# A change to a kernel

A Trainium2 kernel in raw Bass. Each change is traced through the code before it is run; then its result is given, and at the end why.

## The inputs

From the reference program:

~~~python
D_MODEL = 1024
BATCH = 1
SEQ = 1024
DEPTH = 2
N_MIXERS = 2
N_LAYERS_A = (DEPTH + 1) // 2
N_LAYERS_B = DEPTH // 2
CHUNK = 64
EPS = 1e-6
GDN_HEADS = 8
GDN_DK = 128
GDN_DV = 128
GDN_CONV = 4
GDN_QK = GDN_HEADS * GDN_DK
GDN_V = GDN_HEADS * GDN_DV
GDN_QKV = 2 * GDN_QK + GDN_V
GDN_IN = 2 * GDN_QK + 2 * GDN_V + 2 * GDN_HEADS
GLA_HEADS = 4
GLA_DK = D_MODEL // 2 // GLA_HEADS
GLA_DV = D_MODEL // GLA_HEADS
GLA_GATE_RANK = 16
GLA_TAU = 16.0
GLA_K = GLA_HEADS * GLA_DK
GLA_V = GLA_HEADS * GLA_DV
GLA_IN = 2 * GLA_K + 2 * GLA_V + GLA_GATE_RANK
D_FF = 2816
FFN_CONV = 3
kernel_name = "hybrid_gdn_gla_convglu_sandwich"
_drawn_inputs = setup_inputs
def setup_inputs(seed: int = 0) -> dict:
    key = jax.random.key(seed)
    ks = jax.random.split(key, 20)
    f32 = jnp.float32
    nrm = lambda k, shape, scale: jax.random.normal(k, shape, f32) * scale
    gain = lambda k, shape: 1.0 + 0.05 * jax.random.normal(k, shape, f32)
    dt = jnp.exp(jax.random.uniform(ks[4], (N_LAYERS_A, GDN_HEADS), f32,
                                    np.log(1e-3), np.log(1e-1)))
    return {
        "x": jax.random.normal(ks[0], (BATCH, SEQ, D_MODEL), f32),
        "gdn_w_in": nrm(ks[1], (N_LAYERS_A, D_MODEL, GDN_IN), D_MODEL ** -0.5),
        "gdn_conv_w": nrm(ks[2], (N_LAYERS_A, GDN_CONV, GDN_QKV), GDN_CONV ** -0.5),
        "gdn_a_log": jnp.log(jax.random.uniform(ks[3], (N_LAYERS_A, GDN_HEADS), f32, 1.0, 16.0)),
        "gdn_dt_bias": dt + jnp.log(-jnp.expm1(-dt)),
        "gdn_o_norm": gain(ks[5], (N_LAYERS_A, GDN_DV)),
        "gdn_w_out": nrm(ks[6], (N_LAYERS_A, GDN_V, D_MODEL), GDN_V ** -0.5),
        "gla_w_in": nrm(ks[7], (N_LAYERS_B, D_MODEL, GLA_IN), D_MODEL ** -0.5),
        "gla_w_gate_up": nrm(ks[8], (N_LAYERS_B, GLA_GATE_RANK, GLA_K), GLA_GATE_RANK ** -0.5),
        "gla_gate_bias": nrm(ks[9], (N_LAYERS_B, GLA_K), 0.1),
        "gla_o_norm": gain(ks[10], (N_LAYERS_B, GLA_DV)),
        "gla_w_out": nrm(ks[11], (N_LAYERS_B, GLA_V, D_MODEL), GLA_V ** -0.5),
        "mix_pre_norm": gain(ks[12], (DEPTH, D_MODEL)),
        "mix_post_norm": gain(ks[13], (DEPTH, D_MODEL)),
        "ffn_pre_norm": gain(ks[14], (DEPTH, D_MODEL)),
        "ffn_post_norm": gain(ks[15], (DEPTH, D_MODEL)),
        "ffn_w_up": nrm(ks[16], (DEPTH, D_MODEL, 2 * D_FF), D_MODEL ** -0.5),
        "ffn_conv_w": nrm(ks[17], (DEPTH, FFN_CONV, 2 * D_FF), FFN_CONV ** -0.5),
        "ffn_w_down": nrm(ks[18], (DEPTH, D_FF, D_MODEL), D_FF ** -0.5),
    }
def setup_inputs(seed=0):
    import zlib
    import numpy as np
    out = dict(_drawn_inputs(seed))
    spreads = {}
    factors = {}
    for name, (base, spread) in spreads.items():
        noise = np.random.default_rng([zlib.crc32(name.encode()), seed]).standard_normal(out[name].shape)
        drawn = base * np.exp(spread * noise) if base else spread * noise
        out[name] = __import__('jax').numpy.asarray(drawn.astype(out[name].dtype))
    for name, factor in factors.items():
        out[name] = (out[name] * factor).astype(out[name].dtype)
    return out
~~~

## The kernel

This version passes the check below. Parts that the changes do not touch are left out, as marked.

~~~python
from contextlib import ExitStack
import concourse.bass as bass
from concourse import mybir
P = 128
T = 1024
D = 1024
KT = D // P
NT = T // P
HALF = 512
EPS = 1e-6
F32 = mybir.dt.float32
F32R = mybir.dt.float32r
ACT = mybir.ActivationFunctionType
ALU = mybir.AluOpType
AX_X = mybir.AxisListType.X
# ... lines 16 to 30 left out
    def sem(name):
        made.append(ctx.enter_context(nc.semaphore(tag + name)))
        return made[-1]
# ... lines 34 to 44 left out
def ffn(nc, ctx, layer, w_up, conv_w, w_down, x_hi, x_lo, acc):
    sb, ps = buffers(nc, ctx)
    n_ = f"f{layer}_"
    sem = semaphores(nc, ctx, n_)
# ... lines 49 to 64 left out
    s_silu = sem("gate_activated")
# ... lines 66 to 81 left out
    def sync(sp):
# ... lines 83 to 91 left out
        def body(g):
# ... lines 93 to 102 left out
    def gpsimd(pool):
        def split(g, c):
            pool.wait_ge(s_hi, 6 * g + c + 1)
            k = slot(c)
            pool.tensor_tensor(w_lo[k][:, :], raw[k][:, :], w_hi[k][:, :].bitcast(F32), ALU.subtract) \
                .then_inc(s_lo, 1)
        def body(g):
# ... lines 110 to 112 left out
    def scalar(act):
        def high(g, c):
            act.wait_ge(s_raw[slot(c)], 16 * turn(g, c) + 16)
            if isinstance(g, int):
                if c >= RING:
                    act.wait_ge(s_up, c - RING + 1)
            elif c in (3, 4):
                act.wait_ge(s_bank, 2 * NT * g)
            else:
                act.wait_ge(s_up, 4 * g + (0, 1, 2, None, None, 3)[c])
            act.activation(w_hi[slot(c)][:, :], raw[slot(c)][:, :], ACT.Copy).then_inc(s_hi, 1)
        def silu(g, j):
            act.wait_ge(s_conv, 4 * g + 2 * j + 1)
            act.activation(gate[:, :], gate[:, :], ACT.Silu).then_inc(s_silu, 1)
# ... lines 127 to 133 left out
        def body(g):
# ... lines 135 to 152 left out
    def add_down(dve, g, start, stop):
        for b in range(start, stop):
            dve.wait_ge(s_bank, 2 * NT * g + b + 1)
            part = acc[:, b // 2, (b % 2) * HALF:(b % 2 + 1) * HALF]
            dve.tensor_tensor(part, down_ps[b % 4][:, :], part, ALU.add).then_inc(s_free, 1)
    def add_tile(dve, c, s):
        for half in range(2):
            dve.wait_ge(s_bank, 2 * NT * (GROUPS - 1) + 2 * c + half + 1)
            part = acc[:, bass.ds(c, 1), half * HALF:(half + 1) * HALF].rearrange("p a d -> p (a d)")
            dve.tensor_tensor(part, down_ps[2 * s + half][:, :], part, ALU.add).then_inc(s_free, 1)
    def vector(dve):
        def conv(g, k, out, down=None):
# ... lines 165 to 176 left out
            dve.scalar_tensor_tensor(out=out[:, 2:T], in0=src[:, 0:T - 2], scalar=w[:, 0, 0:1],
                                     in1=out[:, 2:T], op0=ALU.mult, op1=ALU.add).then_inc(s_conv, 1)
        def hidden(g, j, down=None):
# ... lines 180 to 183 left out
            dve.wait_ge(s_silu, 2 * g + j + 1)
# ... lines 185 to 194 left out
        def body(g):
# ... lines 196 to 219 left out
    def tensor(pe):
# ... lines 221 to 235 left out
        def body(g):
# ... lines 237 to 249 left out
def token_pass(nc, tag, consts, x_in, x_out, post_gain, pre_gain, x_hi, x_lo, acc=None, lead=None,
               mixed=None, w_out=None):
    ident, eps = consts["ident"], consts["eps"]
    ctx = ExitStack()
    with ctx:
        sb, ps = buffers(nc, ctx)
        n_ = tag + "_"
        sem = semaphores(nc, ctx, n_)
# ... lines 258 to 362 left out
        def _(act):
# ... lines 364 to 368 left out
            def m_deviation(i, s):
# ... lines 370 to 377 left out
                act.activation(std[s][:, 0:1], ss[s][:, 0:1], ACT.Sqrt, scale=1.0 / D,
                               bias=eps[:, 0:1]).then_inc(s_mstd, 1)
            def x_deviation(i, s):
# ... lines 381 to 386 left out
                act.activation(std[1 - s][:, 1:2], ss[1 - s][:, 1:2], ACT.Sqrt, scale=1.0 / D,
                               bias=eps[:, 0:1]).then_inc(s_xstd, 1)
# ... lines 389 to 413 left out
        def split_weight(engine, kt):
            engine.wait_ge(s_whi, kt + 1)
            engine.tensor_tensor(w_lo[:, kt, :], w_raw[kt % 4][:, :], w_hi[:, kt, :].bitcast(F32),
                                 ALU.subtract).then_inc(s_wlo[kt % 2], 1)
        def mixed_low(engine, i, s):
            engine.wait_ge(s_ohi, i * 2 + s + 1)
            engine.tensor_tensor(o_lo[s][:, :, :], o_raw[s][:, :, :], o_hi[s][:, :, :].bitcast(F32),
                                 ALU.subtract).then_inc(s_olo, 1)
        @block.gpsimd
        def _(pool):
            def step(i, s, lags):
# ... lines 425 to 428 left out
                if post_gain is not None and 0 in lags:
                    pool.wait_ge(s_post, i * 2 + s + 1)
                    pool.wait_ge(s_xin[s], 16 * i + 16)
                    pool.tensor_tensor(xn[s][:, :], xn[s][:, :], xt[s][:, :], ALU.add).then_inc(s_xn, 1)
# ... lines 433 to 439 left out
        def _(dve):
            def step(i, s, lags):
# ... lines 442 to 460 left out
                if 2 in lags:
                    at = bass.ds((i * 2 + s - 2) * P, P)
                    dve.wait_ge(s_xhi, i * 2 + s - 1)
                    dve.tensor_tensor(x_lo[:, :, at], turned[s][:, :, :], x_hi[:, :, at].bitcast(F32),
                                      ALU.subtract).then_inc(s_free, 1)
# ... lines 466 to 477 left out
        def _(pe):
# ... lines 479 to 488 left out
            def product(s, half, kt):
# ... lines 490 to 515 left out
def constants(nc, ctx):
# ... lines 517 to 520 left out
    eps = sb("eps", [P, 1])
# ... lines 522 to 548 left out
def first_pass(nc, consts, x_in, pre_gain, x_hi, x_lo):
    ident, eps = consts["ident"], consts["eps"]
    ctx = ExitStack()
    with ctx:
        sb, ps = buffers(nc, ctx)
        sem = semaphores(nc, ctx, "first_")
# ... lines 555 to 579 left out
        def _(act):
            def deviation(c):
# ... lines 582 to 586 left out
                act.activation(std[:, c:c + 1], ss[:, c:c + 1], ACT.Sqrt, scale=1.0 / D,
                               bias=eps[:, 0:1]).then_inc(s_std, 1)
            def high(c):
                act.wait_ge(s_turn, c + 1)
                act.activation(x_hi[:, :, c * P:(c + 1) * P], turned[c % RINGS][:, :, :], ACT.Copy).then_inc(s_hi, 1)
# ... lines 592 to 598 left out
        def _(dve):
# ... lines 600 to 609 left out
            def low(c):
                at = slice(c * P, (c + 1) * P)
                dve.wait_ge(s_hi, c + 1)
                dve.tensor_tensor(x_lo[:, :, at], turned[c % RINGS][:, :, :], x_hi[:, :, at].bitcast(F32),
                                  ALU.subtract).then_inc(s_lo, 1)
# ... lines 615 to 632 left out
GATE_KINDS = 6
G_LOG, G_BETA, G_CUM, G_CUM_EXP, G_TO_END, G_CHUNK = range(GATE_KINDS)
B = 16
# ... lines 636 to 645 left out
def wide(column, n=P):
    return column.unsqueeze(2).to_broadcast([P, column.shape[1], n])
def each(mask, n=NT):
    return mask.unsqueeze(1).to_broadcast([mask.shape[0], n, mask.shape[1]])
def gdn(nc, consts, w_in, w_gates, conv_w, a_log, dt_bias, o_gain, x_hi, x_lo, mixed, cum_rows):
    ident, upper, ones, eps = consts["ident"], consts["upper"], consts["ones"], consts["eps"]
    ctx = ExitStack()
    with ctx:
        sb, ps = buffers(nc, ctx)
        sem = semaphores(nc, ctx, "g_")
# ... lines 656 to 662 left out
        qT, kT, vT = (sb(f"g_{x}T", [P, T]) for x in "qkv")
# ... lines 664 to 669 left out
        decay = chunks("decay")
        from_start = chunks("fromstart")
# ... lines 672 to 679 left out
        columns = sb("g_columns", [P, T])
        cumT = sb("g_cumT", [H * NT, P])
        wTn = chunks("wTn")
        qdT = chunks("qdT")
# ... lines 684 to 688 left out
        hg = sb("g_hg", [P, GATE_KINDS, NT])
# ... lines 690 to 698 left out
        ssk, stdk, rsk, ssq, stdq, rq = (sb(f"g_{x}", [P, NT]) for x in ("ssk", "stdk", "rsk", "ssq", "stdq", "rq"))
# ... lines 700 to 713 left out
        pm = ps("g_pm", [P, T])
# ... lines 715 to 721 left out
        def by_chunk(x, at=0):
            return x[:, at:at + T].rearrange("p (c t) -> p c t", c=NT)
# ... lines 724 to 731 left out
        s_set = sem("pads_set")
        s_a = sem("projection_half_done")
        s_u = sem("projection_half_evicted")
        s_conv, s_silu = sem("conv_done"), sem("conv_activated")
# ... lines 736 to 741 stand in the diff
        s_kk, s_at = sem("key_products_done"), sem("coupling_matrix_made")
        s_near, s_back, s_first = sem("near_blocks_copied"), sem("near_inverse_turned"), sem("near_inverse_spread")
        s_qtok, s_qsq = sem("queries_by_token_in_psum"), sem("query_squares_made")
        s_qss, s_qstd = sem("query_squares_summed"), sem("query_norms_made")
        s_ct, s_m1p, s_m1 = sem("coupling_made"), sem("coupling_product_done"), sem("coupling_product_copied")
        s_x, s_t = sem("join_products_done"), sem("blocks_joined")
        s_g, s_ap = sem("query_key_products_done"), sem("query_key_products_decayed")
        s_vtok, s_vb = sem("values_by_token_in_psum"), sem("values_scaled")
        s_kb, s_kn = sem("keys_decayed_from_start"), sem("keys_decayed_to_end")
        s_qd = sem("queries_decayed")
# ... lines 752 to 758 left out
        def peeled(h):
            return isinstance(h, int) and h == 0
        def final(h):
            return isinstance(h, int) and h == H - 1
# ... lines 763 to 769 left out
        def heads(engine, body, after):
            body(0)
            with engine.Fori(1, H - 1) as h:
                body(h)
            body(H - 1)
            after(H)
        @block.sync
        def _(sp):
# ... lines 778 to 788 left out
            sp.dma_start(rate[:, :], a_log.partition_broadcast(P)).then_inc(s_rates, 16)
            sp.dma_start(dt[:, :], dt_bias.partition_broadcast(P)).then_inc(s_rates, 16)
            sp.dma_start(taps[:, :, :], conv_w).then_inc(s_taps, 16)
# ... lines 792 to 798 stand in the diff
            sp.wait_ge(s_rows, 16)
            load_columns(0)
            def body(h):
                for k in (1, 2) if final(h) else (1, 2, 3, 4):
                    sp.wait_ge(s_lo, begun(h, k - SLOTS))
                    load(h, k)
                    if k == 1 and not final(h):
# ... lines 806 to 808 left out
            heads(sp, body, lambda h: store(h - 1))
            sp.wait_ge(s_ost, 16 * H)
        @block.gpsimd
        def _(pool):
# ... lines 813 to 818 left out
            def split(h, k):
                pool.wait_ge(s_hi, begun(h, k))
                s = slot(k)
                pool.tensor_tensor(w_lo[s][:, :], raw[s][:, :], w_hi[s][:, :].bitcast(F32), ALU.subtract) \
                    .then_inc(s_lo, 1)
            def coupling(h, n):
                if n:
                    pool.wait_ge(s_m1p, 2 * J * h + 2 * n)
                pool.tensor_tensor(cT[:, :, :], aT[:, :, :], each(masks[:, JOINS[n], :]), ALU.mult) \
                    .then_inc(s_ct, 1)
            def near_blocks(h):
                pool.drain()
                pool.wait_ge(s_at, h + 1)
                for q in range(4):
# ... lines 833 to 835 left out
                    ins = pool.tensor_tensor(near[at, :, :], aT[at, :, at], each(ones[at, 0:2 * B]), ALU.mult)
                ins.then_inc(s_near, 1)
                pool.drain()
            def spread(h, i):
                pool.wait_ge(s_back, 2 * h + i + 1)
                pool.tensor_tensor((first, firstT)[i][:, :, :].rearrange("p c (q x) -> p c q x", q=4),
                                   back[i][:, 0, :, :].unsqueeze(2).to_broadcast([P, NT, 4, 2 * B]),
                                   in_quarter[:, :].unsqueeze(1).unsqueeze(3).to_broadcast([P, NT, 4, 2 * B]),
                                   ALU.mult).then_inc(s_first, 1)
            split(0, -1)
            split(0, 0)
# ... lines 847 to 856 stand in the diff
                coupling(h, 2)
                if not peeled(h):
                    pool.wait_ge(s_kdp, 8 * h)
                pool.wait_ge(s_fac, h + 1)
                pool.tensor_tensor(kn[:, :, :], kt[:, :, :], wide(factor_end[:, :]), ALU.mult).then_inc(s_kn, 1)
                pool.wait_ge(s_kc, h + 1)
                pool.tensor_tensor(kb[:, :, :], kt[:, :, :], wide(hg[:, G_CUM_EXP, :]), ALU.mult).then_inc(s_kb, 1)
                if not final(h):
                    split(h, 4)
            heads(pool, body, lambda h: None)
        @block.scalar
        def _(act):
            def high(h, k):
                s = slot(k)
                act.wait_ge(s_raw[s], 16 * (2 * h + (k + 1) // 2) + 16)
                if not (peeled(h) and k < 1):
                    act.wait_ge(s_a, halves(h, k - SLOTS, 1))
                act.activation(w_hi[s][:, :], raw[s][:, :], ACT.Copy).then_inc(s_hi, 1)
            def evict(h, k, half):
                cols = slice(half * HALF, (half + 1) * HALF)
                if k == 0 and not peeled(h):
                    act.wait_ge(s_g, h)
                act.wait_ge(s_a, halves(h, k, half))
                if k == 3 or (final(h) and k == 2):
                    if half == 0 and not peeled(h):
                        act.wait_ge(s_ost, 16 * h)
                    act.activation(zc[:, cols], pa[:, cols], ACT.Silu).then_inc(s_u, 1)
                    return
                out = u[1] if k in (0, 2) else u[0]
                ins = act.activation(out[:, pad + half * HALF:pad + (half + 1) * HALF], pa[:, cols], ACT.Copy)
                if k in (0, 1):
                    row = taps[:, bass.ds(3 * h + 2 * k, 1), :]
                    ins = act.activation((qT, vT)[k][:, cols], pa[:, cols], ACT.Copy, scale=row[:, 0, pad:pad + 1])
                ins.then_inc(s_u, 1)
# ... lines 891 to 903 stand in the diff
                    act.wait_ge(s_ct, J * h)
                act.activation(aT[:, :, :], by_chunk(pm), ACT.Square).then_inc(s_ksq, 1)
                if not peeled(h):
                    act.wait_ge(s_kb, h)
                act.activation(kt[:, :, :], by_chunk(pm), ACT.Copy).then_inc(s_kc, 1)
            def key_deviation(h):
                act.wait_ge(s_kss, h + 1)
                act.activation(stdk[:, :], ssk[:, :], ACT.Sqrt, bias=eps[:, 0:1]).then_inc(s_kstd, 1)
            def scan(h, projects, scans):
                beside = {}
                if projects:
# ... lines 915 to 934 stand in the diff
                act.drain()
            def output_squares(h):
                act.activation(inv[:, :, :], on[:, :, :], ACT.Square).then_inc(s_sqo, 1)
            def output_deviation(h):
                act.wait_ge(s_sso, h + 1)
                act.activation(stdo[:, :], sso[:, :], ACT.Sqrt, scale=1.0 / P, bias=eps[:, 0:1]) \
                    .then_inc(s_stdo, 1)
            def output_norm(h):
                act.wait_ge(s_rso, h + 1)
                for c in range(NT):
                    ins = act.activation(on[:, c, :], on[:, c, :], ACT.Copy, scale=rso[:, c:c + 1])
                ins.then_inc(s_on, 1)
            def m1_copies(h, n):
                for a in range(2):
                    part = slice(4 * a, 4 * a + 4)
                    act.wait_ge(s_m1p, 2 * J * h + 2 * n + a + 1)
                    if n < J - 1:
                        out, psum = m1[:, part, :], by_chunk(pm)[:, part, :]
                    else:
                        out, psum = m1[:, part, 0:P // 2], by_chunk(pm)[:, part, 0:P // 2]
                    act.activation(out, psum, ACT.Copy).then_inc(s_m1, 1)
            def scale_values(h):
                act.wait_ge(s_vtok, h + 1)
                for c in range(NT):
                    ins = act.activation(vb[:, c, :], by_chunk(pm)[:, c, :], ACT.Copy, scale=stdk[:, c:c + 1])
                ins.then_inc(s_vb, 1)
# ... lines 961 to 974 stand in the diff
                m1_copies(h, 2)
# ... lines 976 to 992 stand in the diff
                act.wait_ge(s_gy, 1)
                act.activation(g_den[:, :, :], g_den[:, :, :], ACT.Exp)
                act.activation(g_abs[:, :, :], g_abs[:, :, :], ACT.Exp, scale=-1.0)
                act.drain()
                act.activation(g_abs[:, :, :], g_abs[:, :, :], ACT.Ln, bias=consts["ones"][:, 0:1]).then_inc(s_gx, 1)
                act.wait_ge(s_gr, 1)
                act.activation(gates[:, :, G_CUM_EXP, :], gates[:, :, G_CUM, :], ACT.Exp)
                act.activation(gates[:, :, G_TO_END, :], g_abs[:, :, :], ACT.Exp)
                act.activation(gates[:, :, G_CHUNK, :], total_ps.rearrange("p (h c) -> p h c", h=H), ACT.Exp)
# ... lines 1002 to 1004 left out
            high(0, -1)
            high(0, 0)
            gate_exps()
# ... lines 1008 to 1014 stand in the diff
                scan(h, True, not peeled(h))
                prepare(h)
            heads(act, body, lambda h: (scan(h, False, True), output_copy(h - 1), output_squares(h - 1), output_deviation(h - 1),
                                        output_norm(h - 1)))
        @block.vector
        def _(dve):
# ... lines 1021 to 1035 left out
            def conv_q(h, some):
                conv(qT, u[1], 3 * h, halves(h, 0, 1), some)
# ... lines 1038 to 1042 left out
            def update_state(h, c):
# ... lines 1044 to 1048 left out
                else:
                    dve.scalar_tensor_tensor(out=state[:, :], in0=state[:, :], scalar=chunk_decay[:, c:c + 1],
                                             in1=added, op0=ALU.mult, op1=ALU.add).then_inc(s_state, 1)
            def start_head(h):
                dve.drain()
# ... lines 1054 to 1073 stand in the diff
                dve.tensor_reduce(out=ssk[:, :], in_=aT[:, :, :], axis=AX_X, op=ALU.add).then_inc(s_kss, 1)
            def key_factors(h):
                dve.wait_ge(s_kstd, h + 1)
                dve.reciprocal(rsk[:, :], stdk[:, :])
                dve.drain()
                dve.tensor_tensor(factor[:, :], rsk[:, :], rsk[:, :], ALU.mult)
                dve.drain()
                dve.tensor_tensor(factor[:, :], factor[:, :], hg[:, G_BETA, :], ALU.mult)
                dve.drain()
                if not peeled(h):
                    dve.wait_ge(s_kn, h)
                dve.tensor_tensor(factor_end[:, :], factor[:, :], hg[:, G_TO_END, :], ALU.mult).then_inc(s_fac, 1)
                dve.tensor_tensor(decay[:, :, :], decay[:, :, :], wide(factor[:, :]), ALU.mult)
            def coupling_matrix(h):
                dve.drain()
                dve.wait_ge(s_kk, h + 1)
                dve.tensor_tensor(aT[:, :, :], by_chunk(pm), decay[:, :, :], ALU.mult).then_inc(s_at, 1)
# ... lines 1091 to 1095 left out
            def near_turned(h):
                dve.drain()
                dve.wait_ge(s_near, h + 1)
                columns = near[:, :, :].rearrange("p c (b i) -> p i (c b)", b=2)
# ... lines 1100 to 1107 left out
            def near_rows(h, some):
                a, x = eights(lane_a), eights(lane_x)
                for r in some:
                    product = wide_row[:, 0:2 * r * r].rearrange("p (b m j) -> p b m j", b=2, m=r)
# ... lines 1112 to 1116 left out
            def near_joined(h, second):
# ... lines 1118 to 1120 left out
                product = wide_row[:, :].rearrange("p (i m j) -> p i m j", i=n, m=n)
                def rows(m):
                    return m.unsqueeze(2).to_broadcast([P, n, n, n])
                def columns(m):
                    return m.rearrange("p j m -> p m j").unsqueeze(1).to_broadcast([P, n, n, n])
                dve.drain()
                if not second:
                    dve.tensor_tensor(product, rows(a[:, n:B, 0:n]), columns(x[:, 0:n, 0:n]), ALU.mult)
                    dve.drain()
                    dve.tensor_reduce(out=y, in_=product, axis=AX_X, op=ALU.add)
# ... lines 1131 to 1137 stand in the diff
                    held = (wide_row, rowsT)[i][:, :].rearrange("p (m half i) -> p m half i", half=2, i=B)
                    for half in range(2):
                        dve.tensor_scalar(held[:, :, half, :], source, in_half[:, half:half + 1], None, ALU.mult)
                dve.drain()
                if not peeled(h):
                    dve.wait_ge(s_first, 2 * h)
                for i in range(2):
                    dve.transpose(back[i][:, :, :, :].rearrange("p d c (b m) -> p m (c b) d", b=2),
                                  (wide_row, rowsT)[i][:, :].rearrange("p (m e) -> p m e", m=B)).then_inc(s_back, 1)
            def scan(h, projects, scans):
                beside = {}
                if projects:
                    beside = {0: lambda: coupling_matrix(h),
# ... lines 1151 to 1163 stand in the diff
                    if n in beside:
                        beside[n]()
            def output_sums(h):
                dve.wait_ge(s_sqo, h + 1)
                dve.tensor_reduce(out=sso[:, :], in_=inv[:, :, :], axis=AX_X, op=ALU.add)
                dve.drain()
                dve.tensor_tensor(sso[:, :], sso[:, :], rq[:, :], ALU.mult)
                dve.drain()
                dve.tensor_tensor(sso[:, :], sso[:, :], rq[:, :], ALU.mult).then_inc(s_sso, 1)
            def output_norm(h):
                dve.wait_ge(s_stdo, h + 1)
                dve.reciprocal(rso[:, :], stdo[:, :])
                dve.drain()
                dve.tensor_tensor(rso[:, :], rso[:, :], rq[:, :], ALU.mult).then_inc(s_rso, 1)
# ... lines 1178 to 1181 left out
            def join(h, n):
                for a in range(2):
# ... lines 1184 to 1187 left out
                    if n == J - 1:
                        low, high = slice(0, P // 2), slice(P // 2, P)
                        dve.tensor_tensor(invT[low, part, high], invT[low, part, high], x[low, 1, :, high],
                                          ALU.subtract).then_inc(s_t, 1)
                        continue
# ... lines 1193 to 1204 stand in the diff
                conv_v(h, (1,))
# ... lines 1206 to 1218 stand in the diff
                if not final(h):
                    key_chain(h + 1)
            def lane_sets():
                dve.tensor_reduce(out=in_half[:, 0:1], in_=masks[:, 1, :], axis=AX_X, op=ALU.add)
                dve.tensor_reduce(out=in_quarter[:, :], in_=ident[:, :].rearrange("p (q x) -> p q x", q=4),
                                  axis=AX_X, op=ALU.add)
# ... lines 1225 to 1227 left out
                dve.tensor_scalar(in_half[:, 1:2], in_half[:, 0:1], -1.0, 1.0, ALU.mult, ALU.add)
            def make_gates():
                dve.wait_ge(s_gwhi, 1)
                dve.tensor_tensor(gate_lo[:, :, :], gate_raw[:, :, :], gate_hi[:, :, :].bitcast(F32),
                                  ALU.subtract).then_inc(s_gwlo, 1)
# ... lines 1233 to 1252 left out
                dve.reciprocal(gates[:, :, G_BETA, :], g_den[:, :, :])
                dve.wait_ge(s_gc, 1)
                dve.tensor_copy(gates[:, :, G_CUM, :], cum_ps.rearrange("p (h c) -> p h c", h=H))
                dve.tensor_copy(g_y[:, :, :], cum_ps.rearrange("p (h c) -> p h c", h=H)).then_inc(s_cum, 1)
                dve.drain()
                dve.tensor_tensor(g_abs[:, :, :], total_ps.rearrange("p (h c) -> p h c", h=H),
                                  gates[:, :, G_CUM, :], ALU.subtract).then_inc(s_gr, 1)
                dve.wait_ge(s_cumTp, 1)
                dve.tensor_copy(cumT[:, :], cumT_ps).then_inc(s_cumT, 1)
                dve.wait_ge(s_gates, 1)
            make_gates()
# ... lines 1264 to 1274 stand in the diff
            def fill(h, *some):
                for n in some:
                    if final(h) and n >= 24:
                        return
                    k, half, part = n // 8, n // 4 % 2, n % 4
                    s = slot(k)
                    cols = slice(half * HALF, (half + 1) * HALF)
                    if part == 0:
                        pe.wait_ge(s_lo, begun(h, k))
                        if not (peeled(h) and n < 0):
                            pe.wait_ge(s_u, halves(h, k, half) - 2)
                    for kt_ in range(part * KT // 4, (part + 1) * KT // 4):
                        f = slice(kt_ * P, (kt_ + 1) * P)
                        last = product3(pe, pa[:, cols], w_hi[s][:, f], w_lo[s][:, f], x_hi[:, kt_, cols],
                                        x_lo[:, kt_, cols], kt_ == 0, kt_ == KT - 1)
                    if part == 3:
                        last.then_inc(s_a, 1)
            def scan_value(h, c):
# ... lines 1293 to 1300 left out
                pe.matmul(out, wTn[:, c, :], state[:, :], start=False, stop=True).then_inc(s_vnp, 1)
# ... lines 1302 to 1317 left out
            def keys_by_token(h):
                pe.wait_ge(s_silu, 3 * h + 1)
                if not peeled(h):
                    pe.wait_ge(s_wn, h)
                turn(by_chunk(kT)).then_inc(s_ktok, 1)
            def key_products(h):
                pe.wait_ge(s_kc, h + 1)
                for c in range(NT):
                    at = slice(c * P, (c + 1) * P)
                    last = pe.matmul(pm[:, at], kT[:, at], kT[:, at], start=True, stop=True)
# ... lines 1328 to 1339 stand in the diff
                last.then_inc(s_g, 1)
            def values_by_token(h):
                pe.wait_ge(s_silu, 3 * h + 3)
                pe.wait_ge(s_ap, h + 1)
                turn(by_chunk(vT)).then_inc(s_vtok, 1)
            low, high = slice(0, P // 2), slice(P // 2, P)
# ... lines 1346 to 1373 left out
            def w_product(h):
# ... lines 1375 to 1377 left out
                for c in range(NT):
                    last = pe.matmul(pm[:, c * P:(c + 1) * P], kb[:, c, :], invT[:, c, :], start=True, stop=True)
                last.then_inc(s_w, 1)
            def prepare(h):
                def some(*fills):
                    if not peeled(h):
                        fill(h, *fills)
# ... lines 1385 to 1391 stand in the diff
                    pe.wait_ge(s_oc, h)
                joined(h, 0)
                some(17, 18)
# ... lines 1395 to 1401 left out
                joined(h, 1)
                some(21, 22)
                coupled(h, 2)
# ... lines 1405 to 1419 stand in the diff
                pe.wait_ge(s_gwlo, 1)
                token_logits(pe, logitsT_ps, x_hi, x_lo, gate_hi, gate_lo).then_inc(s_lp, 1)
            def gates_turned():
# ... lines 1423 to 1435 left out
            def first_scan():
                gate_logits()
                fill(0, -8, -7)
                gates_turned()
                fill(0, -6, -5, -4, -3)
                decays_summed()
                fill(0, -2, -1)
                decay_rows()
                fill(0, *range(0, 6))
                keys_by_token(0)
# ... lines 1446 to 1459 stand in the diff
                    first_scan()
                else:
                    scan(h)
                prepare(h)
# ... lines 1464 to 1468 left out
            heads(pe, body, after)
# ... lines 1470 to 1475 left out
def gla(nc, consts, w_in, w_small, w_up, bias, o_gain, x_hi, x_lo, mixed):
    ident, eps, masks = consts["ident"], consts["eps"], consts["masks"]
# ... lines 1478 to 1482 left out
    with ctx:
        sb, ps = buffers(nc, ctx)
        sem = semaphores(nc, ctx, "l_")
# ... lines 1486 to 1497 left out
        qT, kT, bh, attn, tmp, qd, kd = (sb("l_" + x, [P, T]) for x in ("qT", "kT", "bh", "attn", "tmp", "qd", "kd"))
# ... lines 1499 to 1508 left out
        pm = ps("l_pm", [P, T])
        pt = ps("l_pt", [P, 2 * T])
        lowT_ps = pm[0:GLA_RANK, :]
        def by_chunk(x):
            return x[:, :].rearrange("p (c t) -> p c t", c=NT)
# ... lines 1514 to 1533 left out
        def peeled(h):
            return isinstance(h, int) and h == 0
        block = ctx.enter_context(nc.Block())
        def heads(engine, body, after):
            body(0)
            with engine.Fori(1, H) as h:
                body(h)
            after(H)
        @block.sync
        def _(sp):
# ... lines 1544 to 1555 left out
            sp.dma_start(b[:, :], bias).then_inc(s_in, 16)
            sp.dma_start(gain[:, :], o_gain).then_inc(s_in, 16)
            def body(h):
# ... lines 1559 to 1567 left out
        def _(pool):
            def split(h, k):
                pool.wait_ge(s_hi, GLA_TILES * h + k + 1)
                s = k % SLOTS
                pool.tensor_tensor(w_lo[s][:, :], raw[s][:, :], w_hi[s][:, :].bitcast(F32), ALU.subtract) \
                    .then_inc(s_lo, 1)
            def body(h):
# ... lines 1575 to 1580 left out
        def _(act):
            def high(h, k):
                act.wait_ge(s_raw[k % SLOTS], 16 * (3 * h + k // 2) + 16)
                if not (peeled(h) and k < SLOTS):
                    act.wait_ge(s_a, HALVES * h + 2 * (k - SLOTS) + 2)
                act.activation(w_hi[k % SLOTS][:, :], raw[k % SLOTS][:, :], ACT.Copy).then_inc(s_hi, 1)
            def evict(h, n):
                act.wait_ge(s_a, HALVES * h + n + 1)
                cols = slice(n % 2 * HALF, (n % 2 + 1) * HALF)
                out = (qT, kT, *vT, *r)[n // 2]
                act.activation(out[:, cols], pa[:, cols], ACT.Copy,
                               scale=float(GLA_DK) ** -0.5 if n < 2 else 1.0).then_inc(s_u, 1)
                if n % 2:
                    high(h, n // 2 + SLOTS)
# ... lines 1595 to 1626 left out
            def prepare(h):
# ... lines 1628 to 1641 left out
                act.activation(kt[:, :, :], by_chunk(pm), ACT.Copy).then_inc(s_kt, 1)
# ... lines 1643 to 1650 left out
            def body(h):
# ... lines 1652 to 1657 left out
        def _(dve):
            def update_state(h, c):
# ... lines 1660 to 1666 left out
                dve.scalar_tensor_tensor(out=out[:, :], in0=state[c % 2][:, :], scalar=cd[:, c:c + 1], in1=psum,
                                         op0=ALU.mult, op1=ALU.add).then_inc(s_state, 1)
            def gate_biased(h, half):
# ... lines 1670 to 1672 left out
                dve.tensor_scalar(y[:, cols], pa[:, cols], b[:, bass.ds(h, 1)], None, ALU.add).then_inc(s_y, 1)
# ... lines 1674 to 1687 left out
            def level_exponent(h, n):
# ... lines 1689 to 1693 left out
                dve.tensor_tensor(ex[n % 2][:, :].rearrange("p (b t) -> p b t", t=2 * s), blocks, middle,
                                  ALU.subtract).then_inc(s_sub, 1)
# ... lines 1696 to 1714 left out
            def output_sums(h):
                dve.wait_ge(s_sqo, h + 1)
                dve.tensor_reduce(out=sso[:, :], in_=on[:, :, :], axis=AX_X, op=ALU.add).then_inc(s_sso, 1)
            def output_norm(h):
                dve.wait_ge(s_stdo, h + 1)
                dve.reciprocal(rso[:, :], stdo[:, :])
                dve.drain()
                dve.tensor_tensor(on[:, :, :], pt[:, :].rearrange("p (c d) -> p c d", c=NT),
                                  wide(rso[:, :], GLA_DV), ALU.mult).then_inc(s_on, 1)
# ... lines 1724 to 1754 left out
            def prepare(h):
# ... lines 1756 to 1785 left out
            def body(h):
# ... lines 1787 to 1796 left out
        def _(pe):
# ... lines 1798 to 1816 left out
            def scan_chunk(h, c):
# ... lines 1818 to 1830 left out
                pe.matmul(out, by_chunk(attn)[:, c, :], v[:, c, :], start=c == 0, stop=True).then_inc(s_o, 1)
# ... lines 1832 to 1880 left out
            def prepare(h):
                for m in range(N + 1):
                    level_product(h, m)
                    if m == 2 and not peeled(h):
                        output_turn(h - 1)
                    if m == N - 1:
                        if not peeled(h):
                            pe.wait_ge(s_og, 2 * h)
                        pe.wait_ge(s_u, HALVES * h + 8)
                        for j in range(2):
                            last = turn(pt[:, :].rearrange("p (c d) -> p c d", c=NT)[:, :, j * P:(j + 1) * P],
                                        by_chunk(vT[j]))
                        last.then_inc(s_vp, 1)
                    project_half(h, 4 + m)
                pe.wait_ge(s_qk, h + 1)
                pe.wait_ge(s_lacc, M * h + M)
                turn(by_chunk(pm), by_chunk(kd)).then_inc(s_ktp, 1)
            def body(h):
# ... lines 1899 to 1989 left out
~~~

## The check

Each version is built for the chip and then run in the instruction-level simulator with its race detector on. The run must end, and the outputs must be finite and agree with the reference within bounds. A version can fail by a data race, a semaphore race, a deadlock, NaN or inf, wrong values, a read of memory that it has not written, or a refusal by the build. The simulator fills memory that was never written with NaN and refuses most reads of bytes that still belong to an earlier tile.

## Change 1, to the kernel above

~~~diff
--- before.py
+++ after.py
@@ -736,6 +736,7 @@
         s_cum, s_cumTp, s_cumT = sem("decay_sums_copied"), sem("decay_rows_in_psum"), sem("decay_rows_copied")
         s_rows, s_col = sem("decay_rows_stored"), sem("decay_by_columns_loaded")
         s_rso = sem("output_factors_made")
+        s_inverted, s_fsx = sem("near_blocks_inverted"), sem("decay_from_start_made")
         s_dm, s_dx = sem("decay_exponent_made"), sem("decay_exps_made")
         s_ktok, s_ksq, s_kc = sem("keys_by_token_in_psum"), sem("key_squares_made"), sem("keys_copied")
         s_kss, s_kstd, s_fac = sem("key_squares_summed"), sem("key_norms_made"), sem("key_factors_made")
@@ -792,7 +793,7 @@
             sp.dma_start(gain[:, :], o_gain).then_inc(s_taps, 16)
             def load_columns(h):
                 if not peeled(h):
-                    sp.wait_ge(s_dx, 2 * h)
+                    sp.wait_ge(s_dx, h)
                 sp.dma_start(columns[:, :], cum_rows[bass.ds(h, 1), :].partition_broadcast(P)).then_inc(s_col, 16)
             sp.wait_ge(s_cumT, 1)
             sp.dma_start(cum_rows.rearrange("h (c t) -> (h c) t", c=NT), cumT[:, :]).then_inc(s_rows, 16)
@@ -847,10 +848,14 @@
             def body(h):
                 split(h, 1)
                 near_blocks(h)
+                if peeled(h):
+                    split(h, 2)
+                pool.wait_ge(s_inverted, h + 1)
+                coupling(h, 0)
                 spread(h, 0)
                 spread(h, 1)
-                coupling(h, 0)
-                split(h, 2)
+                if not peeled(h):
+                    split(h, 2)
                 if not final(h):
                     split(h, 3)
                 coupling(h, 1)
@@ -891,13 +896,16 @@
             def silu(x, count):
                 act.wait_ge(s_conv, count)
                 act.activation(x[:, :], x[:, :], ACT.Silu).then_inc(s_silu, 1)
-            def decay_exps(h):
+            def from_start_exp(h):
+                act.wait_ge(s_col, 16 * h + 16)
+                if not peeled(h):
+                    act.wait_ge(s_qd, h)
+                act.activation(from_start[:, :, :], by_chunk(columns), ACT.Exp).then_inc(s_fsx, 1)
+            def decay_exp(h):
+                if not peeled(h):
+                    act.wait_ge(s_ap, h)
                 act.wait_ge(s_dm, h + 1)
-                act.activation(decay[:, :, :], decay[:, :, :], ACT.Exp).then_inc(s_dx, 1)
-                act.wait_ge(s_col, 16 * h + 16)
-                if not peeled(h):
-                    act.wait_ge(s_qd, h)
-                act.activation(from_start[:, :, :], by_chunk(columns), ACT.Exp).then_inc(s_dx, 1)
+                act.activation(decay[:, :, :], by_chunk(columns), ACT.Exp).then_inc(s_dx, 1)
             def key_squares(h):
                 act.wait_ge(s_ktok, h + 1)
                 if not peeled(h):
@@ -915,20 +923,21 @@
                     beside = {0: lambda: high(h, 1),
                               1: lambda: evict(h, 0, 0),
                               3: lambda: (evict(h, 0, 1), high(h, 2)),
-                              5: lambda: evict(h, 1, 0),
-                              6: lambda: silu(qT, 3 * h + 2)}
+                              5: lambda: evict(h, 1, 0)}
                 for n in range(NT):
                     if scans:
                         act.wait_ge(s_vnp, 8 * (h - 1) + n + 1)
                         act.activation(vn[n % 2][:, :], pt[:, T:T + P], ACT.Copy).then_inc(s_vn, 1)
+                    if n == 0 and projects and not peeled(h):
+                        evict(h - 1, 3, 1)
                     if n in beside:
                         beside[n]()
-                if projects:
-                    act.wait_ge(s_qtok, h + 1)
-                    act.activation(wTn[:, :, :], by_chunk(pm), ACT.Square).then_inc(s_qsq, 1)
-                    evict(h, 1, 1)
-                    if not final(h):
-                        high(h, 3)
+            def query_squares(h):
+                act.wait_ge(s_qtok, h + 1)
+                act.activation(wTn[:, :, :], by_chunk(pm), ACT.Square).then_inc(s_qsq, 1)
+            def query_deviation(h):
+                act.wait_ge(s_qss, h + 1)
+                act.activation(stdq[:, :], ssq[:, :], ACT.Sqrt, bias=eps[:, 0:1]).then_inc(s_qstd, 1)
             def output_copy(h):
                 act.wait_ge(s_kdp, 8 * h + 8)
                 act.activation(on[:, :, :], by_chunk(pt), ACT.Copy).then_inc(s_oc, 1)
@@ -961,14 +970,19 @@
             def prepare(h):
                 if not peeled(h):
                     output_copy(h - 1)
-                m1_copies(h, 0)
+                if peeled(h):
+                    evict(h, 1, 1)
+                    m1_copies(h, 0)
+                else:
+                    m1_copies(h, 0)
+                    evict(h, 1, 1)
+                if not final(h):
+                    high(h, 3)
                 if not peeled(h):
                     output_squares(h - 1)
-                act.wait_ge(s_qss, h + 1)
-                act.activation(stdq[:, :], ssq[:, :], ACT.Sqrt, bias=eps[:, 0:1]).then_inc(s_qstd, 1)
-                if not peeled(h):
                     output_deviation(h - 1)
                     output_norm(h - 1)
+                silu(qT, 3 * h + 2)
                 evict(h, 2, 0)
                 m1_copies(h, 1)
                 silu(vT, 3 * h + 3)
@@ -976,17 +990,20 @@
                 evict(h, 2, 1)
                 if not final(h):
                     high(h, 4)
+                query_squares(h)
+                if not final(h):
+                    from_start_exp(h + 1)
                 scale_values(h)
                 if not final(h):
+                    decay_exp(h + 1)
                     evict(h, 3, 0)
                     silu(kT, 3 * h + 4)
                 act.wait_ge(s_w, h + 1)
                 act.activation(wTn[:, :, :], by_chunk(pm), ACT.Copy, scale=-1.0).then_inc(s_wn, 1)
                 if not final(h):
                     key_squares(h + 1)
-                    decay_exps(h + 1)
                     key_deviation(h + 1)
-                    evict(h, 3, 1)
+                query_deviation(h)
             def gate_exps():
                 act.wait_ge(s_rates, 32)
                 act.activation(rate[:, :], rate[:, :], ACT.Exp)
@@ -1008,7 +1025,8 @@
             evict(0, -1, 0)
             evict(0, -1, 1)
             silu(kT, 1)
-            decay_exps(0)
+            from_start_exp(0)
+            decay_exp(0)
             key_squares(0)
             key_deviation(0)
             def body(h):
@@ -1054,20 +1072,18 @@
                 if not peeled(h):
                     dve.wait_ge(s_kb, h)
                 dve.tensor_copy(hg[:, :, :].unsqueeze(1), gates[:, bass.ds(h, 1), :, :])
+            def key_chain(h):
+                mask_decay(h)
+                key_sums(h)
+                key_factors(h)
             def head_decay(h):
                 dve.drain()
-                dve.wait_ge(s_col, 16 * h + 16)
-                dve.tensor_tensor(decay[:, :, :], by_chunk(columns), wide(hg[:, G_CUM, :]), ALU.subtract)
-                dve.drain()
-                dve.tensor_scalar(decay[:, :, :], decay[:, :, :], 0.0, None, ALU.min).then_inc(s_dm, 1)
-            def key_chain(h):
-                start_head(h)
-                head_decay(h)
-                key_sums(h)
-                mask_decay(h)
-                key_factors(h)
+                dve.wait_ge(s_fsx, h + 1)
+                dve.tensor_tensor(by_chunk(columns), by_chunk(columns), wide(hg[:, G_CUM, :]), ALU.subtract)
+                dve.drain()
+                dve.tensor_scalar(columns[:, :], columns[:, :], 0.0, None, ALU.min).then_inc(s_dm, 1)
             def mask_decay(h):
-                dve.wait_ge(s_dx, 2 * h + 1)
+                dve.wait_ge(s_dx, h + 1)
                 dve.tensor_tensor(decay[:, :, :], decay[:, :, :], each(upper[:, :]), ALU.mult)
             def key_sums(h):
                 dve.wait_ge(s_ksq, h + 1)
@@ -1131,7 +1147,8 @@
                 else:
                     dve.tensor_tensor(product, rows(x[:, n:B, n:B]), columns(y), ALU.mult)
                     dve.drain()
-                    dve.tensor_reduce(out=x[:, n:B, 0:n], in_=product, axis=AX_X, op=ALU.add, negate=True)
+                    dve.tensor_reduce(out=x[:, n:B, 0:n], in_=product, axis=AX_X, op=ALU.add, negate=True) \
+                        .then_inc(s_inverted, 1)
             def near_back(h):
                 dve.drain()
                 for i, source in enumerate((square(lane_x).rearrange("p i m -> p m i"), square(lane_x))):
@@ -1151,13 +1168,12 @@
                               1: lambda: near_turned(h),
                               2: lambda: near_rows(h, range(1, 7)),
                               3: lambda: (near_rows(h, (7,)), near_joined(h, False)),
-                              4: lambda: (near_joined(h, True), conv_q(h, (1,))),
-                              5: lambda: near_back(h),
+                              4: lambda: (near_joined(h, True), near_back(h)),
+                              5: lambda: conv_q(h, (1,)),
                               6: lambda: conv_q(h, (2, 3))}
                     if peeled(h):
                         beside[0] = lambda: (coupling_matrix(h), conv_q(h, (1, 2, 3)))
-                        beside[4] = lambda: near_joined(h, True)
-                        del beside[6]
+                        del beside[5], beside[6]
                 for n in range(NT):
                     if scans and n < NT - 1:
                         update_state(h - 1, n)
@@ -1193,12 +1209,19 @@
                     was, wasT = (inv, invT) if n else (first, firstT)
                     dve.tensor_tensor(inv[:, part, :], was[:, part, :], x[:, 0], ALU.subtract)
                     dve.tensor_tensor(invT[:, part, :], wasT[:, part, :], x[:, 1], ALU.subtract).then_inc(s_t, 1)
-            def prepare(h):
+            def query_sums(h):
                 dve.wait_ge(s_qsq, h + 1)
                 dve.tensor_reduce(out=ssq[:, :], in_=wTn[:, :, :], axis=AX_X, op=ALU.add).then_inc(s_qss, 1)
-                if not peeled(h):
+            def query_factors(h):
+                dve.wait_ge(s_qstd, h + 1)
+                dve.reciprocal(rq[:, :], stdq[:, :])
+                dve.drain()
+                dve.tensor_scalar(rq[:, :], rq[:, :], float(P) ** -0.5, None, ALU.mult)
+                dve.drain()
+            def prepare(h):
+                if not peeled(h):
+                    query_factors(h - 1)
                     output_sums(h - 1)
-                dve.tensor_tensor(qdT[:, :, :], by_chunk(qT), from_start[:, :, :], ALU.mult).then_inc(s_qd, 1)
                 join(h, 0)
                 if not peeled(h):
                     output_norm(h - 1)
@@ -1206,13 +1229,15 @@
                 if not peeled(h):
                     output_gate(h - 1)
                 conv_v(h, (2, 3))
-                dve.wait_ge(s_qstd, h + 1)
-                dve.reciprocal(rq[:, :], stdq[:, :])
-                dve.drain()
-                dve.tensor_scalar(rq[:, :], rq[:, :], float(P) ** -0.5, None, ALU.mult)
+                dve.wait_ge(s_silu, 3 * h + 2)
+                dve.tensor_tensor(qdT[:, :, :], by_chunk(qT), from_start[:, :, :], ALU.mult).then_inc(s_qd, 1)
                 dve.tensor_copy(chunk_decay[:, :], hg[:, G_CHUNK, :])
                 join(h, 1)
                 join(h, 2)
+                query_sums(h)
+                if not final(h):
+                    start_head(h + 1)
+                    head_decay(h + 1)
                 dve.wait_ge(s_g, h + 1)
                 dve.tensor_tensor(attn[:, :, :], by_chunk(pm), decay[:, :, :], ALU.mult).then_inc(s_ap, 1)
                 conv_next_k(h, range(GDN_TAPS))
@@ -1264,11 +1289,13 @@
             dve.wait_ge(s_taps, 32)
             dve.wait_ge(s_set, 1)
             conv(kT, u[0], 1, halves(0, -1, 1), range(GDN_TAPS))
+            start_head(0)
+            head_decay(0)
             key_chain(0)
             def body(h):
                 scan(h, True, not peeled(h))
                 prepare(h)
-            heads(dve, body, lambda h: (scan(h, False, True), output_sums(h - 1), output_norm(h - 1),
+            heads(dve, body, lambda h: (scan(h, False, True), query_factors(h - 1), output_sums(h - 1), output_norm(h - 1),
                                         output_gate(h - 1)))
         @block.tensor
         def _(pe):
@@ -1328,12 +1355,12 @@
                 last.then_inc(s_kk, 1)
             def queries_by_token(h):
                 pe.wait_ge(s_silu, 3 * h + 2)
-                pe.wait_ge(s_at, h + 1)
                 turn(by_chunk(qT)).then_inc(s_qtok, 1)
             def output_turn(h):
                 pe.wait_ge(s_on, h + 1)
                 turn(on).then_inc(s_oT, 1)
             def query_key_products(h):
+                pe.wait_ge(s_qsq, h + 1)
                 for c in range(NT):
                     at = slice(c * P, (c + 1) * P)
                     last = pe.matmul(pm[:, at], kT[:, at], qT[:, at], start=True, stop=True)
@@ -1385,7 +1412,7 @@
                 if peeled(h):
                     fill(h, *range(16, 24))
                 pe.wait_ge(s_first, 2 * h + 2)
-                pe.wait_ge(s_qsq, h + 1)
+                pe.wait_ge(s_at, h + 1)
                 coupled(h, 0)
                 some(16)
                 if not peeled(h):
@@ -1405,15 +1432,17 @@
                 some(23)
                 joined(h, 2)
                 fill(h, 24)
+                queries_by_token(h)
+                fill(h, 25)
                 query_key_products(h)
-                fill(h, 25)
+                fill(h, 26)
                 values_by_token(h)
-                fill(h, 26, 27)
+                fill(h, 27, 28)
                 w_product(h)
-                fill(h, 28)
+                fill(h, 29)
                 if not final(h):
                     keys_by_token(h + 1)
-                    fill(h, 29, 30)
+                    fill(h, 30)
                     key_products(h + 1)
                     fill(h, 31)
             def gate_logits():
@@ -1446,14 +1475,11 @@
                 fill(0, 6, 7)
                 key_products(0)
                 fill(0, *range(8, 16))
-                queries_by_token(0)
             def scan(h):
                 for c in range(NT):
                     scan_value(h - 1, c)
                     fill(h, 2 * c)
                     scan_output(h - 1, c)
-                    if c == NT - 1:
-                        queries_by_token(h)
                     fill(h, 2 * c + 1)
             def body(h):
                 if peeled(h):
~~~

### Trace

**Step 1. The hunks in order.**
- Semaphores: `s_inverted` and `s_fsx` are added.
- sp: `load_columns` waits `s_dx >= h` instead of `2 * h`.
- pool: `coupling(h, 0)` moves ahead of `spread`, behind `s_inverted`. For head 0, `split(h, 2)` comes earlier.
- act: `decay_exps` splits into `from_start_exp` and `decay_exp`. `silu(qT)`, `query_squares`, `query_deviation`, `evict(h,1,1)`, `high(h,3)` and `evict(h,3,1)` move.
- dve: the exponent is now formed in `columns`. `key_chain` is reordered, `near_back` and `conv_q` shift slots, and `qdT`, `query_sums` and `query_factors` move.
- pe: `queries_by_token` (PSUM `pm`) moves after `joined(h, 2)`. The `s_at` wait moves to `coupled(h, 0)`, and fills 25 to 30 shift.

**Step 2. `columns`, now written by DVE.** Could the next DMA overwrite it too early? `load_columns(h+1)` waits `s_dx >= h+1`. With one increment per head, that value means `decay_exp(h)` has finished, and it is the last reader. `from_start_exp(h)` ran earlier on the same engine, and `head_decay(h)` precedes it through `s_dm`. For h=0 the load has no `s_dx` wait, then `s_col`=16, `s_fsx`=1, `s_dm`=1, `s_dx`=1. Head 1 needs `s_dx >= 1`; head 7 needs 7. DVE reads the DMA's bytes after `s_fsx >= h+1`, which Act raises after `s_col >= 16 * h + 16`. The in-place subtract and min have a `dve.drain()` between them. The operands are float32 SBUF, legal for both engines.

**Step 3. `decay` and `from_start`.** `decay_exp(h+1)` waits `s_ap >= h+1`, the end of DVE's read of `decay` for `attn`. The earlier readers are older DVE work. `mask_decay(h+1)` waits `s_dx >= h+2`, and several drains in `key_factors` stand before the next multiply of `decay`. `from_start_exp(h+1)` waits `s_qd >= h+1`, so the old table has been read. The new one is seen by DVE through `s_fsx`, before `qdT` of that head. Both are ordered.

**Step 4. `hg` copied earlier.** `start_head(h+1)` now precedes `attn(h)`. `chunk_decay` is copied from `hg` before it, and a drain follows. Pool's `kb(h)` reads `hg`; the wait `s_kb >= h+1` covers it. Is that a cycle? Pool reaches `kb(h)` after `coupling(h, 2)`, which needs `s_m1p >= 6h+4` (J=3) from coupling product 1, after `s_kdp >= 8h` from the scan (for h>0), and after `s_fac`, `s_kc`, raised before the scan. None waits for this DVE point. `key_factors(h+1)` reads the new `hg`, as it should.

**Step 5. `pm`.** The `s_at` wait left `queries_by_token`. Who now protects the key products that `coupling_matrix` reads? `pe.wait_ge(s_at, h + 1)` stands before `coupled(h, 0)`, and no queries are turned before that point any more. After `joined(h, 2)`, is `pm` free for the transposes? The passing version wrote `pm` at this place in `query_key_products` with only a fill between and no printed wait. The body of `joined` is left out, but the products cannot be formed without the `m1` copies that read `pm`. That join products lie outside `pm` is consistent with the `s_oc` wait on `pt` before `joined(h, 0)`. Then `s_qsq` guards `query_key_products`, `s_g` and `s_ap` guard `attn` against `values_by_token`, and Act's `scale_values` follows `s_vtok`.

**Step 6. `wTn`, shared by squares and −w.** `query_squares(h)` waits `s_qtok`, which PE raises after the whole scan that read the old `wTn`. DVE's `query_sums(h)` reads the squares before it raises `s_ap`. PE turns values only after `s_ap`, Act passes `s_vtok` and then `s_w`, and only then overwrites `wTn`. Between read and `s_ap` DVE also drains. No race.

**Step 7. `ssq`, `stdq`, `rq`.** `query_deviation(h)` ends Act's `prepare(h)`. DVE takes it in `query_factors(h)` during `prepare(h+1)`, before `output_sums(h)`. `query_sums(h+1)` rewrites `ssq` only after `s_qstd >= h+1` was met. Act rewrites `stdq` after `s_qss >= h+2`, later than the reciprocal. The last head gets `query_factors(h - 1)` in `after(H)`, with `s_qstd`=8 reached. Both reciprocal and scale are drained.

**Step 8. Queries.** `silu(qT)` waits `s_conv >= 3h+2` and precedes `silu(vT)`, so the counts 3h+2, 3h+3, 3h+4 keep their meaning. It still precedes `evict(h, 2, 0)`, which overwrites `u[1]`. `qdT` waits `s_silu >= 3h+2`. Its read of `qT` against `evict(h+1, 0, 0)`: DVE does `qdT` before `join(h, 1)`, and PE reaches `s_g` after later joins, while Act has also met `s_qd` in `from_start_exp`. That closes it.

**Step 9. Head 0 for deadlock.** PE runs fills 16 to 23 before `s_first`. Fill 16 needs `split(0, 2)`; pool does it before `s_inverted`. Fill 20 needs `evict(0, 1, 1)`; Act does it before `m1_copies(0, 0)`. DVE does `near_joined` second (`s_inverted`=1) and `near_back` at n=4, so pool's `coupling` and `spread` proceed, then `coupled(0, 0)`. `high(0, 3)` follows and feeds `split(0, 3)`. It moves.

**Step 10. A middle head, h=3.** Act n=0: `vn`, then `evict(2, 3, 1)`, whose fill 31 was issued in PE's `prepare(2)`. Fill 4 of head 3 needs it and comes at c=2. Eviction order (3,0), (3,1), (0,0) is kept. In `prepare`, after `output_copy(2)`, Act does `m1_copies(3, 0)` before `evict(3, 1, 1)`. PE needs only `s_first`, `s_at`, `s_ct`, and fill 16 needs `evict(3, 1, 0)` from the scan. Fill 20 needs `evict(3, 1, 1)`, next on Act. Output: Act `output_deviation` waits `s_sso`, raised before `join(3, 0)`; `output_norm` waits `s_rso`, after that join, whose inputs are already made. DVE reaches `head_decay(4)` waiting `s_fsx >= 5`; Act gives it right after `query_squares(3)`, needing `s_col >= 80`, loaded at k=1. PE then has `s_qsq`; `s_g`, `s_ap`, `s_vtok` follow. Fill 27 precedes `evict(3, 3, 0)`. No cycle shows.

**Step 11. Last head, h=7.** Its k=2 tile is z; fills from 24 return. The branch omits `from_start_exp`, `decay_exp` and `start_head` on both engines alike. The trailing `scan(8)` has `projects` False, so it evicts nothing. Counts match.

**Step 12. `cT` and `aT`.** `coupling(h, 0)` writes `cT` after `s_at`, hence after key products that follow PE's last read of it. `key_squares(h+1)` overwrites `aT` after `s_ct >= 3(h+1)`, still the last coupling. `near_back` starts with a drain after the increment of `s_inverted`.

**Step 13. Weighing.** No fault was found. The riskiest new access is DVE's in-place write of `columns` between two Act reads and a DMA. It is closed by `dve.wait_ge(s_fsx, h + 1)`, `act.wait_ge(s_dm, h + 1)` and `sp.wait_ge(s_dx, h)`. Left-out bodies (`joined`, `output_gate`, buffer aliases) leave some doubt. The forecast is a pass.

Verdict before the run: it passes the check (chance of passing: 85 in 100).

### Result

The version passed the check. It also gave the right result on a Trainium2 chip.

## Why change 1 passed

A near version deadlocked:

~~~text
DeadlockException: Deadlock detected!
simulate(): machine quiescent with 52 timeline(s) still parked — deadlock:
  core 0 I-10107: parked on SemWait { wait: SyncWait { sync_type: semaphore, id: 118, ant_name: Some("g_w_low"), wait_mode: sem_ge_reg, wait_value: None, wait_reg: Some("SP_tmp_373") }, receive_overhead_ns: 0 }
  core 0 I-1179: parked on SemWait { wait: SyncWait { sync_type: semaphore, id: 166, ant_name: Some("g_join_products_done"), wait_mode: sem_ge_imm, wait_value: Some(1), wait_reg: None }, receive_overhead_ns: 7 }
[cut]
~~~

From that version to this one:

~~~diff
--- before.py
+++ after.py
@@ -971,6 +971,10 @@
                 if not peeled(h):
                     output_copy(h - 1)
-                m1_copies(h, 0)
-                evict(h, 1, 1)
+                if peeled(h):
+                    evict(h, 1, 1)
+                    m1_copies(h, 0)
+                else:
+                    m1_copies(h, 0)
+                    evict(h, 1, 1)
                 if not final(h):
                     high(h, 3)
~~~

The easiest break is head 0. The change moves `evict(h, 1, 1)` out of Act's scan into `prepare`. On PE, head 0 alone runs `fill(h, *range(16, 24))` before `pe.wait_ge(s_first, 2 * h + 2)` and `coupled(h, 0)`. Fill 20 is k=2, half 1, part 0, so `pe.wait_ge(s_u, halves(h, k, half) - 2)` asks for the eviction of k=1, half 1.

In the near version Act did `m1_copies(h, 0)` first, waiting for `s_m1p >= 1`. The coupling product that satisfies it lies behind fill 20, and fill 20 lies behind the eviction that Act had not reached. That is a cycle by the code's own waits.

The message fits. `g_join_products_done` with value 1 is `s_x`, likely DVE in `join(0, 0)`: no join product was ever made. The wait on `g_w_low` with `wait_reg` `SP_tmp_373` is likely sp waiting to reuse a weight slot. The Act and PE waits are not in the printed part.

Here `if peeled(h): evict(h, 1, 1)` precedes `m1_copies(h, 0)`. For other heads the printed fills among 16 to 23 are issued by `some(...)` after `coupled(h, 0)`. Fills 19 and 20 are not printed, but they fall between `some(17, 18)` and `some(21, 22)`, so copying first closes no cycle. The run passed the check, and the separate chip run gave the right result.

The trace in hindsight. Step 9 decided it: "Fill 20 needs `evict(0, 1, 1)`; Act does it before `m1_copies(0, 0)`". That is exactly the order in which the near version differs. Step 10 covered the opposite order for a middle head.

Step 6 is false for one head: "Between read and `s_ap` DVE also drains". The drain comes with `start_head(h + 1)` under `if not final(h)`. At h=7 no drain is printed between `query_sums(7)` and `attn`.

Steps 5 and 10 rested on left-out bodies (`joined`, `coupled`), and the time of the column load in step 10 on left-out sp lines. The passing run settles these for the simulator, without showing the lines.

To carry over. When an eviction moves behind a wait on an engine's queue, check the peeled first iteration separately: find which projection fill needs that eviction and whether the fill is issued ahead of the product being waited for.
